# A change to a kernel

A Trainium2 kernel in raw Bass. Each change is traced through the code before it is run; then its result is given, and at the end why.

## The inputs

From the reference program:

~~~python
D_MODEL = 1024
BATCH = 1
SEQ = 512
DEPTH = 2
EPS = 1e-6
N_BRANCHES = 3
POOL_WINDOWS = (2, 4, 8, 16)
POOL_GROUP = 128
POOL_WIDTH = POOL_GROUP * len(POOL_WINDOWS)
SSM_GROUP = 16
SSM_GROUPS = 32
SSM_WIDTH = SSM_GROUP * SSM_GROUPS
SSM_STATE = 64
HEAD_DIM = 64
HEADS_PER_GROUP = 4
ATTN_PATTERNS = ((128, 1), (512, 4), (2048, 16))
ATTN_HEADS = HEADS_PER_GROUP * len(ATTN_PATTERNS)
ATTN_WIDTH = ATTN_HEADS * HEAD_DIM
ATTN_OUT = HEADS_PER_GROUP * HEAD_DIM
ATTN_BLOCK = 128
ROPE_THETA = 10000.0
IN_SPLITS = (POOL_WIDTH, SSM_WIDTH, ATTN_WIDTH, ATTN_WIDTH, ATTN_WIDTH, N_BRANCHES * D_MODEL)
IN_COLS = sum(IN_SPLITS)
PEER_HEADS = 8
PEER_NKEYS = 128
PEER_EXPERTS = PEER_NKEYS * PEER_NKEYS
PEER_QDIM = 256
PEER_TOPK = 16
PEER_CHUNK = 128
kernel_name = "hybrid_pool_s5_dilated_attn_peer"
F32 = jnp.float32
~~~

The reference program's inputs, by name, type and shape:

~~~text
x: float32 [1, 512, 1024]
positions: int32 [1, 512]
norm1_g: float32 [2, 1024]
w_in: float32 [2, 1024, 6400]
pool_w: float32 [2, 4, 128, 128]
pool_scale: float32 [2, 512]
pool_proj: float32 [2, 512, 1024]
ssm_a_re: float32 [2, 32, 64]
ssm_a_im: float32 [2, 32, 64]
ssm_log_dt: float32 [2, 32]
ssm_b_re: float32 [2, 32, 64, 16]
ssm_b_im: float32 [2, 32, 64, 16]
ssm_c_re: float32 [2, 32, 16, 64]
ssm_c_im: float32 [2, 32, 16, 64]
ssm_d: float32 [2, 512]
ssm_glu: float32 [2, 512, 1024]
ssm_proj: float32 [2, 512, 1024]
attn_proj: float32 [2, 256, 1024]
w_out: float32 [2, 1024, 1024]
norm2_g: float32 [2, 1024]
peer_wq: float32 [2, 1024, 2048]
peer_k1: float32 [2, 128, 128]
peer_k2: float32 [2, 128, 128]
peer_u: float32 [2, 16384, 1024]
peer_v: float32 [2, 16384, 1024]
final_g: float32 [1024]
~~~

## The kernel

This version passes the check below. Parts that the changes do not touch are left out, as marked.

~~~python
import math
from collections import deque
from contextlib import ExitStack
import numpy as np
import concourse.bass as bass
from concourse import mybir
F32 = mybir.dt.float32
I32 = mybir.dt.int32
U32 = mybir.dt.uint32
ALU = mybir.AluOpType
ACT = mybir.ActivationFunctionType
AX = mybir.AxisListType
P = 128
L = 512
D = 1024
DEPTH = 2
KD = D // P
NT = L // P
EPS = 1e-6
N = 256
STAGES = 2 * DEPTH
CH = N // 4
POOL_WINDOWS = (2, 4, 8, 16)
PAIRS = 16
HEAD = 64
SLOTS = 4
SCALE = HEAD ** -0.5
NEG = -1e30
LOWEST = -3.0e38
HIST = 16
BLK = 8 * P
RING = 6
PH = 8
TOPK = 16
NKEYS = 128
EXPERTS = NKEYS * NKEYS
PICKS = PH * TOPK
# ... lines 38 to 52 left out
class Steps:
    def __init__(self, eng, sem):
        self.eng, self.sem, self.n = eng, sem, 0
    def step(self, ins):
        ins.then_inc(self.sem, 1)
        self.n += 1
    def settle(self):
        if self.n:
            self.eng.wait_ge(self.sem, self.n)
# ... lines 62 to 115 stand in the diff
    return 2 * (T + 1) + (2 if T else 1)
def att_columns(T):
    w, near = (T + 1) * P, (2 if T else 1) * P
    return ((w, near), (0, w), (w + near, w))
CHAIN = {
# ... lines 121 to 124 left out
    "out": ("PE", "DVE", "ACT"), "wq": ("PE", "ACT"), "score": ("PE", "ACT"), "htok": ("PE", "ACT"), "top": ("DVE",),
    "settle": ("DVE", "ACT"), "angles": ("DVE", "ACT"), "masks": ("PE", "DVE"), "pa": ("DVE", "ACT"), "pb": ("DVE",), "pd": ("DVE",), "ptb": ("DVE",), "pca": ("DVE",),
    "ptab": ("DVE",), "tb": ("PE", "ACT"), "wt": ("PE", "ACT", "DVE"), "drain": ("DVE", "PE", "DVE"),
# ... lines 128 to 134 stand in the diff
    if eng == "PE":
        T = item[2] if kind in ("att_s", "att_p", "att_o") else 0
        return {"mean": (8, .43), "ssm_x": (8, .28), "ssm_y": (24, .28), "att_s": (1, .25 + .0017 * att_blocks(T) * 43), "att_p": (4, .28),
                "att_o": (att_blocks(T), .28), "mix": (2, .43), "glu_gate": (8, .43), "glu_val": (8, .43),
                "branch": (8 if item[-1] < 2 else 4, .43) if kind == "branch" else 0, "score": (4, .28), "htok": (4, .2),
                "tb": (4, .2), "wt": (16, .28), "masks": (2, .3), "drain": (8, .2), "final": (8, .4)}.get(kind, (16, .43))
# ... lines 141 to 151 left out
def prior(item):
    kind, u = item[0], item[1]
    end = lambda *it: (it, final_part(it[0]))
# ... lines 155 to 160 left out
    if kind == "ssm_x":
        ready = [end("ssm_u", u, item[2] // 2)] + ([end("inject", u)] if u % 2 else [])
# ... lines 163 to 167 left out
    if kind in ("ssm_u", "q", "k", "v", "pool_u"):
# ... lines 169 to 182 left out
    if kind in ("glu_gate", "glu_val"):
# ... lines 184 to 193 left out
    if kind == "score":
        if item[2] >= 4:
            return [end("wq", u, item[2]), end("top", 2 * u, item[2] - 4)]
        return [end("wq", u, item[2])] + ([end("top", 2 * u - 1, PH - 1)] if u else [])
    if kind == "top":
        return [end("score", u // 2, item[2])] + ([(("settle", u - 1, PH - 1), 0)] if u else [])
# ... lines 200 to 209 stand in the diff
    if kind == "tb":
        return [end("ptb", u)]
    if kind == "wt":
        return [end("pca", u), end("pd", u), end("ptb", u)]
    return []
# ... lines 215 to 227 stand in the diff
        return ("gate",) + item[1:], 2
    return item, freeing_part(item)
def ordinals(kinds):
    out = {}
    for item in ORDER:
        if item[0] in kinds:
# ... lines 234 to 241 left out
    for mm in range(4):
# ... lines 243 to 248 left out
PARS = ("tab0", "tb0", "tb1", "ca0", "ca1", "wt0", "tab1", "tb2", "tb3", "ca2", "ca3", "wt1")
def pieces_of(item):
    kind, u = item[0], item[1]
    if kind in ("ssm_u", "q", "k", "out", "pool_u"):
        return [(kind, 2 * item[2] + i) for i in range(2)]
    if kind == "v":
        return [("v", 2 * item[2] + i) for i in range(2)]
    if kind == "ssm_x":
        m = item[2]
        return ([("par", f"tab{m // 2}")] if m % 2 == 0 else []) + [("par", f"tb{m}")]
    if kind == "ssm_y":
        i = item[2]
        return [("par", f"ca{2 * i}"), ("par", f"ca{2 * i + 1}"), ("par", f"wt{i}")]
    if kind == "mix":
        return [("mix",)] if item[2] == 0 else []
    if kind in ("glu_gate", "glu_val"):
        return [(kind, item[2])]
    if kind == "branch":
        return [("branch", item[2], item[3])]
    if kind == "gate":
        return [("gate", 2 * item[2] + i, item[3]) for i in range(2)]
    if kind == "wq":
        return [("wq", 2 * item[2] + i) for i in range(2)]
    return []
def piece_list():
    out, at = [], {}
    for item in RING_UNITS:
# ... lines 276 to 279 left out
PIECE_LIST, PIECE_AT = piece_list()
# ... lines 281 to 293 left out
def make_plan():
# ... lines 295 to 301 left out
    def ready(keys, s):
        return all(k in done and done[k] < s for k in keys)
# ... lines 304 to 341 left out
    while at < len(order) or v < TILES * PICKS or any(queue.values()) or shut or finals:
        slot = {"u": None, "v": None, "PE": [], "ACT": [], "DVE": []}
        chosen = (("settle", u // PICKS, u % PICKS // TOPK), 1 if u % GROUP == GROUP - 1 else 0)
        htok = (("htok", u // PICKS // 2, u // PICKS % 2, 1), 1)
# ... lines 346 to 355 left out
        while finals and ready([(("drain", FINALS[finals[0]][0]), 2)] + prior(("final", finals[0])), s):
# ... lines 357 to 363 left out
        while at < len(order) and pe > 0:
# ... lines 365 to 373 left out
            if left is None:
                if not ready(prior(item), s):
# ... lines 376 to 383 stand in the diff
            k = min(left, max(1, math.ceil(pe / cost)))
            left -= k
# ... lines 386 to 421 left out
def trunk(nc, x_cm, positions, inv_freq, weights, keys, vecs, log_dt, ssm_bc, pool_edge, table_u, table_v, final_g, out_cm):
    par = nc.dram_tensor("ssm_par", (DEPTH * len(PARS) * P, BLK), F32)
    with ExitStack() as ctx:
        def sb(name, shape, dt=F32):
            return ctx.enter_context(nc.sbuf_tensor(name, shape, dt))
        def sem(name):
            return ctx.enter_context(nc.semaphore(name))
# ... lines 429 to 434 left out
        ident = sb("ident", [P, P])
# ... lines 436 to 445 left out
        pool_tail = sb("pool_tail", [P, 4, HIST])
# ... lines 447 to 449 left out
        hT = sb("hT", [P, KD, N])
        TEMP = 9536
        temp = sb("temp", [P, TEMP])
# ... lines 453 to 480 stand in the diff
        rstd = rms
# ... lines 482 to 532 left out
        ps = ctx.enter_context(nc.psum_tensor("ps", [P, 8, 512], F32))
        x_landed = [sem(f"x_landed{half}") for half in range(2)]
        pos_landed = sem("pos_landed")
        small_landed = sem("small_landed")
# ... lines 537 to 543 stand in the diff
        w_landed = [sem(f"w_landed{i}") for i in range(RING)]
        par_stored = [sem(f"par_stored_{n}") for n in PARS]
        bc_landed = sem("bc_landed")
        blocks_ready = sem("blocks_ready")
# ... lines 548 to 553 left out
        bbar_ready = sem("bbar_ready")
# ... lines 555 to 561 stand in the diff
        act_steps = sem("act_steps")
# ... lines 563 to 583 left out
        gate_used = sem("gate_used")
# ... lines 585 to 606 left out
        MASKED = ordinals(("att_s",))
        SOFT = ordinals(("att_e",))
# ... lines 609 to 614 stand in the diff
            return NORMS[("mean", u, which)] if u < STAGES else 2 * STAGES + which
# ... lines 616 to 622 stand in the diff
            sp.dma_start(xT[:, :, 0:N], x_cm[:, 0, :].rearrange("p (k t) -> p k t", t=N)).then_inc(x_landed[0], 16)
            sp.dma_start(vec[:], vecs).then_inc(small_landed, 16)
            sp.dma_start(fing[:], final_g).then_inc(small_landed, 16)
            sp.dma_start(edge[:].rearrange("p g t -> p (g t)"), pool_edge.broadcast_to([P, 4 * HIST])).then_inc(small_landed, 16)
            sp.dma_start(keysT[:], keys[0:P, :]).then_inc(keys_landed, 16)
            for c, (u, name, n) in enumerate(PIECE_LIST):
                layer = u // 2
                if c >= RING:
                    was_u, was, unit = PIECE_LIST[c - RING]
                    if was[0] == "par" and was[1].startswith("tab"):
                        sp.wait_ge(spun, SPUN[("ssm_x", was_u, 2 * int(was[1][3]) + 1)] + 1)
                    elif was[0] == "mix":
                        sp.wait_ge(tiles_done, MIX_END[was_u] + 1)
                    else:
                        sp.wait_ge(tiles_done, unit + 1)
                if name[0] == "par":
                    k = PARS.index(name[1])
                    sp.wait_ge(par_stored[k], (32 if name[1].startswith("tab") else 16) * (layer + 1))
                    sp.dma_start(ring[:, c % RING, :], par[bass.ts(layer * len(PARS) + k, P), :]).then_inc(w_landed[c % RING], 16)
# ... lines 642 to 647 left out
                if u % 2 == 1 and u + 1 < STAGES and name == ("wq", 15):
                    sp.wait_ge(tiles_done, UNIT[("score", u, PH - 1)] + 1)
                    sp.dma_start(keysT[:], keys[bass.ts(layer + 1, P), :]).then_inc(keys_landed, 16)
            for n, (_, t0, width) in enumerate(FINALS):
                sp.wait_ge(final_ready, n + 1)
                sp.dma_start(out_cm[:, t0 // N, :].rearrange("p (k t) -> p k t", t=N)[:, :, t0 % N:t0 % N + width],
                             hT[:, :, t0 % N:t0 % N + width]).then_inc(out_stored, 16)
            sp.wait_ge(out_stored, 16 * len(FINALS))
        first_v = vtok[:].rearrange("p t c -> p (t c)")
# ... lines 657 to 663 stand in the diff
            pool.dma_start(freq, inv_freq).then_inc(pos_landed, 16)
            for layer in range(DEPTH):
                for half in range(2):
                    pool.dma_start(log_in[64 * half:64 * half + 64, layer, :],
                                   log_dt[layer * 2 + half:layer * 2 + half + 1, :].broadcast_to([64, PAIRS])).then_inc(pos_landed, 16)
            pool.dma_start(bc_in.rearrange("p s g c -> p (s g c)"), ssm_bc[0:P, :]).then_inc(bc_landed, 16)
# ... lines 670 to 684 stand in the diff
                    part, cols = slice(64 * g, 64 * g + 64), slice(16 * g, 16 * g + 16)
# ... lines 686 to 689 left out
                pool.sem_inc(blocks_ready, 1)
            blocks(0)
            for i, step in ((0, 4), (1, 16)):
                st.step(pool.affine_select(out=residue[0:step, i, :].rearrange("p (m c) -> p m c", c=step),
                                           in_=residue[0:step, i, :].rearrange("p (m c) -> p m c", c=step),
                                           compare_op=ALU.not_equal, fill=1.0, base=0,
                                           pattern=[[0, P // step], [-1, step]], channel_multiplier=1))
# ... lines 697 to 699 left out
            st.step(pool.affine_select(out=mask_near[:, 0:P], in_=mask_near[:, 0:P], compare_op=ALU.is_ge, fill=NEG, base=0,
                                       pattern=[[1, P]], channel_multiplier=-1))
            st.step(pool.affine_select(out=mask_near[:, P:2 * P], in_=mask_near[:, P:2 * P], compare_op=ALU.is_ge, fill=NEG, base=0,
                                       pattern=[[-1, P]], channel_multiplier=1))
            st.settle()
            pool.sem_inc(masks_made, 1)
# ... lines 706 to 729 left out
                pool.wait_ge(tiles_done, UNIT[("wt", layer - 1, 3)] + 1)
# ... lines 731 to 734 left out
            pool.sem_inc(prep_over, 1)
# ... lines 736 to 751 left out
        def run_pe(pe):
            def need(item):
                for name in pieces_of(item):
                    c = PIECE_AT[(item[1], name)]
# ... lines 756 to 771 stand in the diff
                            end(mm)
                        yield
            def emit(item, part):
                kind, u = item[0], item[1]
                if kind == "drain":
                    tile = item[1]
                    pe.wait_ge(sum_joined, 2 * (tile + 1))
                    for c in range(8):
                        mm = pe.transpose(ps[:, 4 + 2 * (tile % 2) + c // 4, (c % 4) * P:(c % 4 + 1) * P],
                                          tile_sum[:, c * P:(c + 1) * P], ident[:])
                        yield
                    mm.then_inc(sum_turned, 1)
# ... lines 784 to 790 stand in the diff
                        if k == KD - 1:
# ... lines 792 to 823 stand in the diff
                    for tt in range(2):
                        for k in range(KD):
                            mm = pe.matmul(ps[:, b, tt * 256:(tt + 1) * 256], hT[:, k, tt * P:(tt + 1) * P],
# ... lines 827 to 830 left out
                elif kind == "ssm_x":
                    m = item[2]
                    pe.wait_ge(u_copied, 2 * u + m // 2 + 1)
                    name = ("par", f"tb{m}")
# ... lines 835 to 841 stand in the diff
                elif kind == "ssm_y":
                    i = item[2]
                    pe.wait_ge(spun, SPUN[("ssm_x", u, 2 * i + 1)] + 1)
                    for mm_ in range(2):
                        for a in range(4):
                            dst = ps[:, b, mm_ * N + a * CH:mm_ * N + (a + 1) * CH]
                            ca = lambda s: piece(u, ("par", f"ca{2 * i + mm_}"), a * 256 + s * P, P)
                            pe.matmul(dst, ca(0), state[:, mm_, 0, a, 0:CH], start=True, stop=False)
# ... lines 850 to 856 stand in the diff
                            yield
                elif kind == "att_s":
                    _, _, T, h, g = item
# ... lines 860 to 863 left out
                    width = att_columns(T)[g][1]
                    end(pe.matmul(ps[:, b, 0:width], query, kT[part_, m, first:first + width], start=True, stop=True))
                    yield
                elif kind == "att_p":
                    _, _, T, h, part_ = item
                    pe.wait_ge(weigh_ready, SOFT[("att_e", u, T, h)] + 1)
# ... lines 870 to 875 left out
                elif kind == "att_o":
                    _, _, T, h = item
                    pe.wait_ge(p_copied, TURNED[("att_p", u, T, h, att_parts(T) - 1)] + 1)
                    pe.wait_ge(v_ready, 3 * (u + 1))
                    blocks = [(1, t) for t in range(T + 1)] + ([(0, T - 1)] if T else []) + [(0, T)] + [(2, t) for t in range(T + 1)]
                    dst = ps[HEAD * (h % 2):HEAD * (h % 2) + HEAD, b, 0:P]
# ... lines 882 to 946 left out
                elif kind == "tb":
                    _, layer, m, half = item
                    pe.wait_ge(tb_ready, layer + 1)
                    for j in range(4):
                        pair, s = 4 * m + 2 * half + j // 2, j % 2
# ... lines 952 to 956 left out
                elif kind == "wt":
# ... lines 958 to 960 left out
                    for a in range(4):
                        pair = 4 * m + a
# ... lines 963 to 972 left out
            def sum_pick(v):
                tile, k = v // PICKS, v % PICKS
                pe.wait_ge(diag_ready, PE_TURN[v] + 1)
# ... lines 976 to 981 stand in the diff
                mm.then_inc(v_free[v % NV], 1)
# ... lines 983 to 996 left out
        def run_act(act):
            st = Steps(act, act_steps)
            def done_unit(item):
                act.wait_ge(tiles_done, UNIT[item] + 1)
                return bank(item)
            def squares(u, n):
# ... lines 1003 to 1006 left out
            def emit(item, part):
# ... lines 1008 to 1014 left out
                        act.wait_ge(tiles_done, UNIT[("htok", u - 1, 1, 1)] + 1)
                    yield from squares(u, norm_of(u, 0))
                elif kind == "final":
                    tile, t0, width = FINALS[u]
                    if part == 0:
                        act.wait_ge(x_home, 2 * (tile + 1))
                        if u == 0:
                            act.wait_ge(tiles_done, len(RING_UNITS))
                        else:
                            act.wait_ge(out_stored, 16 * u)
                        for i in range(4):
                            act.activation(hT[:, 2 * i:2 * i + 2, t0 % N:t0 % N + width], xT[:, 2 * i:2 * i + 2, t0:t0 + width],
                                           ACT.Square).then_inc(squares_done, 1)
                            yield
                    else:
                        act.wait_ge(final_mean, u + 1)
                        act.wait_ge(normed, 9 * (2 * STAGES + u))
                        act.activation(rms[:, 0:width], ps[:, u, 0:width], ACT.Sqrt, bias=eps[:, 0:1]).then_inc(root_done, 1)
                        yield
                elif kind == "mean":
                    b = done_unit(item)
                    if NORMS[item]:
                        act.wait_ge(normed, 9 * NORMS[item])
                    act.activation(rms[:], ps[:, b, 0:N], ACT.Sqrt, bias=eps[:, 0:1]).then_inc(root_done, 1)
                    act.wait_ge(root_done, NORMS[item] + 1)
                    act.sem_inc(bank_free[b], 1)
# ... lines 1041 to 1051 stand in the diff
                            yield
                    act.wait_ge(u_copied, 2 * u + i + 1)
# ... lines 1054 to 1061 stand in the diff
                            src = ps[32 * j:32 * j + 32, b, :].rearrange("p (m a c) -> p m a c", m=2, a=4)[:, :, a, :]
                            ins = act.activation(dst, src, ACT.Gelu_apprx_tanh)
                            if a == 3 and j == 3:
                                ins.then_inc(y_gelu, 1)
                            yield
                    act.wait_ge(y_gelu, 2 * u + i + 1)
                    act.sem_inc(bank_free[b], 1)
                elif kind in ("q", "k"):
# ... lines 1070 to 1073 left out
                    for q in range(4):
                        to, at = slice(32 * q, 32 * q + 32), 32 * (q ^ 1)
                        ins = act.activation(turn_s[to, :], ps[at:at + 32, b, :], ACT.Copy, scale=1.0 if q % 2 else -1.0)
                        if q == 3:
                            ins.then_inc(swapped, 1)
# ... lines 1079 to 1086 left out
                elif kind == "att_e":
                    n = SOFT[item]
                    act.wait_ge(masked, 4 * (n + 1))
                    width = att_blocks(item[2]) * P
# ... lines 1091 to 1154 left out
                        act.wait_ge(tiles_done, UNIT[("score", u, h - 2)] + 1)
# ... lines 1156 to 1186 left out
                elif kind == "settle":
                    h = item[2]
                    act.wait_ge(shifted, PH * u + h + 1)
                    gate = gates[:, u % 2, h * TOPK:(h + 1) * TOPK]
# ... lines 1191 to 1204 left out
                elif kind == "tb":
                    _, layer, m, half = item
# ... lines 1207 to 1210 left out
                    act.copy(tb_stage[:, m, 512 * half:512 * half + 512], ps[:, b, :]).then_inc(tb_copied, 1)
                    act.wait_ge(tb_copied, n + 1)
                    act.sem_inc(bank_free[b], 1)
                    yield
                elif kind == "wt":
# ... lines 1216 to 1222 stand in the diff
                        dst = wt_stage[32 * i:32 * i + 32, m // 2, 512 * (m % 2):512 * (m % 2) + 512].rearrange("p (a w) -> p a w", a=4)
                        src = ps[0:32, b, :].rearrange("p (a w) -> p a w", a=4)
                        ins = act.copy(dst[:, :, 32 * i + 32:P], src[:, :, 32:P - 32 * i])
                        if i == 2:
                            ins.then_inc(wt_copied, 1)
# ... lines 1228 to 1256 left out
        def run_dve(dve):
            st = Steps(dve, dve_steps)
            ts = Steps(dve, top_steps)
            def done_unit(item):
                dve.wait_ge(tiles_done, UNIT[item] + 1)
                return bank(item)
# ... lines 1263 to 1407 left out
                    dve.wait_ge(tiles_done, UNIT[("wt", layer - 1, 3)] + 1)
# ... lines 1409 to 1451 left out
            def spin(item):
# ... lines 1453 to 1492 left out
                    dve.wait_ge(tiles_done, UNIT[("ssm_y", u, m // 2 - 1)] + 1)
# ... lines 1494 to 1516 left out
                dve.sem_inc(spun, 1)
                yield
            def inject(u):
# ... lines 1520 to 1533 left out
                st.step(dve.tensor_tensor(injected[:, 1, :], injected[:, 1, :], injected[:, 3, :], ALU.add))
# ... lines 1535 to 1551 stand in the diff
                yield
                st.settle()
                st.step(dve.tensor_tensor(sum_a[:, 2:4, 7:E], sum_b[:, 2:4, 7:E], sum_b[:, 2:4, 3:E - 4], ALU.add))
# ... lines 1555 to 1559 left out
                of = (sum_a, sum_b, sum_a, sum_b)
                if u % 2 == 0:
                    for g in range(4):
                        head = of[g][:, g, HIST:2 * HIST]
                        st.step(dve.tensor_tensor(head, head, edge[:, g, :], ALU.mult))
# ... lines 1565 to 1571 stand in the diff
                    yield
# ... lines 1573 to 1584 left out
            def angles():
# ... lines 1586 to 1588 left out
                st.link(dve.tensor_scalar(angle, angle, freq, None, ALU.mult))
                yield
# ... lines 1591 to 1600 stand in the diff
                    st.step(dve.tensor_tensor(mask[:, (NT - 1) * P:], mask[:, (NT - 1) * P:], mask_near[:, P:2 * P], ALU.add))
# ... lines 1602 to 1607 stand in the diff
                full = (lambda s: scores_a[:, h % 4, s * NKEYS:(s + 1) * NKEYS]) if tile % 2 == 0 else (lambda s: scores_b[:, 2 * h + s, :])
                top = lambda s, half: topv[:, s * TOPK + 8 * half:s * TOPK + 8 * half + 8]
                index = lambda s, half: topi[:, s * TOPK + 8 * half:s * TOPK + 8 * half + 8]
# ... lines 1611 to 1622 left out
                dve.sem_inc(topped, 1)
# ... lines 1624 to 1672 left out
            def settle(tile, h):
                n, cols = PH * tile + h, slice(h * TOPK, (h + 1) * TOPK)
                hs, hk = head_s[:, cols], head_k[:, 2 * h * TOPK:2 * (h + 1) * TOPK]
                ts.settle()
                dve.tensor_scalar(gates[:, tile % 2, cols], hs, hs[:, 0:1], None, ALU.subtract).then_inc(shifted, 1)
                yield
                ts.step(dve.scalar_tensor_tensor(expert_f[:, cols], hk[:, 0:TOPK], float(NKEYS), hk[:, TOPK:2 * TOPK], ALU.mult, ALU.add))
                yield
                ts.settle()
                if tile >= 2:
                    last = PICKS * (tile - 2) + TOPK * (h + 1) - 1
                    dve.wait_ge(v_landed[last % NV], 16 * (last // NV + 1))
                dve.tensor_scalar(expert[:, tile % 2, cols], expert_f[:, cols], float(tile // NT * EXPERTS), None,
                                  ALU.add).then_inc(picks_ready, 1)
                yield
            def scale(t0, width, n, gain):
# ... lines 1689 to 1692 left out
                for k in range(KD):
                    dve.scalar_tensor_tensor(hT[:, k, t0 % N:t0 % N + width], xT[:, k, t0:t0 + width], gain[:, k:k + 1],
                                             rstd[:, 0:width], ALU.mult, ALU.mult).then_inc(normed, 1)
                    yield
            def emit(item, part):
# ... lines 1698 to 1703 left out
                elif kind == "final":
                    _, t0, width = FINALS[u]
                    yield from scale(t0, width, 2 * STAGES + u, fing)
                    dve.wait_ge(normed, 9 * (2 * STAGES + u + 1))
                    dve.sem_inc(final_ready, 1)
                elif kind == "ssm_x":
                    yield from spin(item)
                elif kind == "inject":
                    yield from inject(u)
                elif kind in ("q", "k"):
                    b, i, n, t0 = done_unit(item), item[2], ROPED[item], N * (u % 2)
# ... lines 1715 to 1722 stand in the diff
                    st.step(dve.tensor_tensor(two(turn_c), two(ps[:, b, :]), over(cosT), ALU.mult))
                    yield
                    st.step(dve.tensor_tensor(two(turn_s), two(turn_s), over(sinT), ALU.mult))
                    yield
                    st.settle()
                    dve.sem_inc(bank_free[b], 1)
                    dve.tensor_tensor(dst, two(turn_c), two(turn_s), ALU.add).then_inc(roped, 1)
                    yield
                elif kind == "att_s":
                    _, _, T, h, g = item
# ... lines 1733 to 1736 left out
                    if g == 0:
                        dve.wait_ge(roped, 6 * (u + 1))
                        if n:
                            prev = [it for it, i in SOFT.items() if i == n - 1][0]
                            dve.wait_ge(tiles_done, UNIT[("att_p",) + prev[1:] + (att_parts(prev[2]) - 1,)] + 1)
                        st.settle()
                    first, width = att_columns(T)[g]
                    mask = (mask_near[:, 2 * P - width:], mask4[:, NT * P - width:], mask16[:, NT * P - width:])[g]
# ... lines 1745 to 1778 left out
                    dve.wait_ge(tiles_done, UNIT[("branch", u, mm, br)] + 1)
# ... lines 1780 to 1876 left out
            def weigh(g):
                tile, k = g * GROUP // PICKS, g * GROUP % PICKS
                h = k // TOPK
                dve.wait_ge(exp_gate, PH * tile + h + 1)
                share = gate_r[:, h:h + 1]
                if k % TOPK == 0:
                    st.link(dve.reciprocal(share, gate_s[:, tile % 2, h:h + 1]))
                dve.wait_ge(gelued, g + 1)
                dve.scalar_tensor_tensor(w_st[:, g % 3, :], gelu_st[:, g % 3, :], share, gates[:, tile % 2, k:k + GROUP], ALU.mult,
                                         ALU.mult).then_inc(weighed, 1)
# ... lines 1887 to 1994 left out
~~~

## The check

Each version is built for the chip and then run in the instruction-level simulator with its race detector on. The run must end, and the outputs must be finite and agree with the reference within bounds. A version can fail by a data race, a semaphore race, a deadlock, NaN or inf, wrong values, a read of memory that it has not written, or a refusal by the build. The simulator fills memory that was never written with NaN and refuses most reads of bytes that still belong to an earlier tile. The race detector takes semaphore waits and drains, with what follows from them, as order. Queue order serves between TensorE's matmuls and transposes, except in the row-tile case below; on another engine it does not order a compute instruction's write after an earlier compute instruction's read, whatever the distance. It also counts as data races, when nothing orders them, two engines on one PSUM bank and 32-partition quadrant, reads included; two matmuls from different row tiles of one tiling mode into one bank and quadrant; and two Pool instructions in which different Q7 cores both read or both write the same 16 partitions, the cores being counted from each operand's start partition. A wait on an engine's compute instruction covers its earlier compute instructions. Most reads of SBUF or PSUM bytes last written under another tensor's name are refused, padding included.

## Change 1, to the kernel above

~~~diff
--- before.py
+++ after.py
@@ -62,54 +62,44 @@
     def link(self, ins):
         self.step(ins)
         self.settle()
-def first_order():
-    out = [("squares", 0, 0), ("mean", 0, 0), ("angles", 0)]
-    out += [(kind, 0) for kind in ("pa", "pb", "pd", "ptb", "pca", "ptab")]
-    out += [("ssm_u", 0, 0), ("ssm_u", 0, 1)]
-    out += [("q", 0, 0), ("q", 0, 1), ("q", 0, 2), ("k", 0, 0), ("k", 0, 1), ("k", 0, 2)]
-    out += [("masks", 0)]
-    weigh = [[("tb", 0, m, 0), ("tb", 0, m, 1)] for m in range(4)] + [[("wt", 0, m)] for m in range(4)]
-    att = [(T, h) for T in range(2) for h in range(SLOTS)]
-    fill = [[("v", 0, i) for i in range(3)], weigh[0] + weigh[1], weigh[2] + weigh[3] + weigh[4] + weigh[5],
-            weigh[6] + weigh[7], [("ssm_x", 0, 0), ("ssm_x", 0, 1)], [("ssm_y", 0, 0)], [("ssm_x", 0, 2), ("ssm_x", 0, 3)],
-            [("ssm_y", 0, 1)]]
-    out += attention_order(0, att, fill)
-    out += [("pool_u", 0, 0), ("pool_u", 0, 1), ("windows", 0), ("glu_gate", 0, 0), ("glu_val", 0, 0), ("glu_gate", 0, 1),
-            ("glu_val", 0, 1), ("mix", 0, 0), ("mix", 0, 1)]
-    out += [(kind, 1) for kind in ("pa", "pb", "pd", "ptb", "pca", "ptab")]
-    later = [("tb", 1, m, half) for m in range(4) for half in range(2)] + [("wt", 1, m) for m in range(4)]
-    return out + merge_order(0, later) + query_order(0)
+def stage_order(u):
+    pair = lambda mm, b: [("branch", u, mm, b), ("gate", u, mm, b)]
+    prep = lambda layer: [(kind, layer) for kind in ("pa", "pb", "pd", "ptb", "pca", "ptab")] if u == 0 else []
+    weigh = lambda layer: [("tb", layer, m, half) for m in range(4) for half in range(2)] + [("wt", layer, m) for m in range(4)]
+    out = [("squares", u, 0), ("mean", u, 0), ("pool_u", u, 0)] + ([] if u else [("angles", 0)])
+    out += [("pool_u", u, 1), ("windows", u)] + prep(0) + ([("inject", u)] if u % 2 else [])
+    out += [(kind, u, i) for kind in ("q", "k") for i in range(3)] + ([] if u else [("masks", 0)]) + [("v", u, 0)]
+    att = [(2 * (u % 2) + T, h) for T in range(2) for h in range(SLOTS)]
+    fill = [[("v", u, 1), ("v", u, 2)], [("mix", u, 0), ("mix", u, 1)] + pair(0, 0), pair(1, 0), pair(2, 0), pair(3, 0)]
+    if u == 0:
+        fill += [[("ssm_u", u, 0), ("ssm_u", u, 1)], weigh(0)[:8], weigh(0)[8:10]]
+    else:
+        fill += [[("ssm_u", u, 0)], [("ssm_u", u, 1)], []]
+    out += attention_order(u, att, fill) + prep(1)
+    out += [("ssm_x", u, 0), ("ssm_x", u, 1)] + pair(0, 2) + [("ssm_y", u, 0), ("ssm_x", u, 2), ("ssm_x", u, 3)]
+    out += ([] if u else weigh(0)[10:]) + pair(1, 2) + [("ssm_y", u, 1)] + pair(2, 2)
+    out += [(kind, u, i) for i in range(2) for kind in ("glu_gate", "glu_val")] + pair(3, 2)
+    for mm in range(4):
+        out += pair(mm, 1)
+    return out + ([] if u else weigh(1)) + [("out", u, i) for i in range(4)] + [("mean", u, 1)] + query_order(u)
 def attention_order(u, att, fill):
     out = []
     for n, (T, h) in enumerate(att):
         out += [("att_s", u, T, h, g) for g in range(3)] + [("att_e", u, T, h)]
+        out += fill[n][:1]
         if n:
             out.append(("att_o", u) + att[n - 1])
-        out += fill[n]
+        out += fill[n][1:]
         out += [("att_p", u, T, h, part) for part in range(att_parts(T))]
     return out + [("att_o", u) + att[-1]]
-def merge_order(u, later=()):
+def query_order(u):
     out = []
-    for mm in range(4):
-        for b in range(3):
-            out += [("branch", u, mm, b), ("gate", u, mm, b)]
-    return out + [("out", u, i) for i in range(4)] + list(later) + [("mean", u, 1)]
-def query_order(u):
-    out = [("htok", u, 0, 0), ("htok", u, 0, 1)]
     for h in range(PH):
         out += [("wq", u, h), ("score", u, h), ("top", 2 * u, h), ("settle", 2 * u, h)]
+        out += [("htok", u, 0, 0), ("htok", u, 0, 1)] if h == 0 else []
     for h in range(PH):
         out += [("top", 2 * u + 1, h), ("settle", 2 * u + 1, h)]
     return out + [("htok", u, 1, 0), ("htok", u, 1, 1)]
-def stage_order(u):
-    out = [("squares", u, 0), ("mean", u, 0), ("ssm_u", u, 0), ("ssm_u", u, 1)]
-    out += [("inject", u)] if u % 2 else []
-    out += [(kind, u, i) for kind in ("q", "k", "v") for i in range(3)]
-    att = [(2 * (u % 2) + T, h) for T in range(2) for h in range(SLOTS)]
-    fill = [[("ssm_x", u, 0), ("ssm_x", u, 1)], [("ssm_y", u, 0)], [("ssm_x", u, 2), ("ssm_x", u, 3)], [("ssm_y", u, 1)],
-            [("pool_u", u, 0), ("pool_u", u, 1), ("windows", u)], [("glu_gate", u, 0), ("glu_val", u, 0)],
-            [("glu_gate", u, 1), ("glu_val", u, 1)], [("mix", u, 0), ("mix", u, 1)]]
-    return out + attention_order(u, att, fill) + merge_order(u) + query_order(u)
 def att_parts(T):
     return -(-att_blocks(T) // 4)
 def att_blocks(T):
@@ -128,7 +118,7 @@
     "final": ("ACT", "PE", "ACT", "DVE"),
 }
 FINALS = ((TILES - 3, 0, N), (TILES - 2, N, P), (TILES - 1, N + P, P))
-RINGED = ("mean", "ssm_u", "ssm_x", "ssm_y", "q", "k", "v", "att_s", "att_p", "att_o", "pool_u", "mix", "glu_gate", "glu_val",
+RINGED = ("masks", "mean", "ssm_u", "ssm_x", "ssm_y", "q", "k", "v", "att_s", "att_p", "att_o", "pool_u", "mix", "glu_gate", "glu_val",
           "branch", "gate", "out", "wq", "score", "htok", "tb", "wt")
 def weight_of(item, part):
     kind, eng = item[0], CHAIN[item[0]][part]
@@ -200,10 +190,12 @@
     if kind == "settle":
         return [end("top", u, item[2])]
     if kind == "pa":
-        return [end("wt", u - 1, 3)] if u else []
+        return []
     if kind == "pb":
         return [end("pa", u)]
-    if kind in ("pd", "ptab"):
+    if kind == "pd":
+        return [end("pb", u)] + ([end("wt", u - 1, 3)] if u else [])
+    if kind == "ptab":
         return [end("pb", u)]
     if kind in ("ptb", "pca"):
         return [end("pd", u)]
@@ -215,13 +207,16 @@
 def freeing_part(item):
     return {"q": 2, "k": 2, "mean": 1, "gate": 2, "out": 1, "wt": 2}.get(item[0], 1)
 def whole_order():
-    out = first_order()
-    for u in range(1, STAGES):
-        out += stage_order(u)
-    return out
+    return [item for u in range(STAGES) for item in stage_order(u)]
 ORDER = whole_order()
 RING_UNITS = [item for item in ORDER if item[0] in RINGED]
 UNIT = {item: n for n, item in enumerate(RING_UNITS)}
+EARLY = UNIT[("mean", 0, 1)]
+BANK = [n % (8 if n < EARLY else 4) for n in range(len(RING_UNITS))]
+BANK_USES = [BANK[:n].count(BANK[n]) for n in range(len(RING_UNITS))]
+BANK_TOTAL = [BANK.count(b) for b in range(8)]
+def bank_before(n):
+    return max((m for m in range(n) if BANK[m] == BANK[n]), default=None)
 def bank_holder(n):
     item = RING_UNITS[n]
     if item[0] == "branch":
@@ -376,8 +371,8 @@
                     break
                 if not ready(ring_holders(item), s):
                     break
-                if item in UNIT and UNIT[item] >= 4:
-                    if not ready([bank_holder(UNIT[item] - 4)], s):
+                if item in UNIT and bank_before(UNIT[item]) is not None:
+                    if not ready([bank_holder(bank_before(UNIT[item]))], s):
                         break
                 left = weight_of(item, 0)[0]
             cost = weight_of(item, 0)[1]
@@ -453,28 +448,28 @@
         def tcut(at, n):
             assert at + n <= TEMP, (at, n)
             return temp[:, at:at + n]
-        qT = tcut(0, 1536).rearrange("p (m t) -> p m t", t=N)
         merged = tcut(0, 2048).rearrange("p (m t) -> p m t", t=N)
         qh = tcut(0, 1024).rearrange("p (i s t) -> p i s t", i=2, s=2)
-        u4 = tcut(1536, 1024).rearrange("p (g c) -> p g c", c=CH)
-        pool_in = tcut(1536, 4 * (HIST + N)).rearrange("p (g t) -> p g t", g=4)
-        ssmT = tcut(2624, 1024).rearrange("p (m t) -> p m t", t=N)
-        sig = tcut(2624, 1024).rearrange("p (i t) -> p i t", t=2 * N)
-        turn_c = tcut(3648, 512)
-        turn_s = tcut(4160, 512)
-        rate = tcut(6336, 256).rearrange("p (a c) -> p a c", c=CH)
-        rot = tcut(6848, 1024).rearrange("p (i t) -> p i t", t=N)
-        state = tcut(7872, 2 * 2 * 4 * (CH + 1)).rearrange("p (i s a c) -> p i s a c", i=2, s=2, a=4)
-        srow = tcut(3648, 1280)
-        pT = tcut(4928, 1280)
-        weigh_d = tcut(6208, P)
-        glu_sigmoid = tcut(6336, 512)
-        gated = tcut(3648, 512)
-        mixT = tcut(6848, 1024).rearrange("p (g t) -> p g t", t=N)
-        sum_b = tcut(6848, 1088).rearrange("p (g t) -> p g t", g=4)
-        gluT = tcut(7936, 1024).rearrange("p (m t) -> p m t", t=N)
-        sum_a = tcut(7936, 1088).rearrange("p (g t) -> p g t", g=4)
-        attnT = tcut(9024, 512).rearrange("p (m t) -> p m t", t=N)
+        pool_in = tcut(0, 4 * (HIST + N)).rearrange("p (g t) -> p g t", g=4)
+        sum_a = tcut(1088, 1088).rearrange("p (g t) -> p g t", g=4)
+        sig = tcut(2048, 1024).rearrange("p (i t) -> p i t", t=2 * N)
+        attnT = tcut(3072, 512).rearrange("p (m t) -> p m t", t=N)
+        qT = tcut(3584, 1536).rearrange("p (m t) -> p m t", t=N)
+        gated = tcut(3584, 512)
+        rate = tcut(4096, 256).rearrange("p (a c) -> p a c", c=CH)
+        glu_sigmoid = tcut(4352, 512)
+        sum_b = tcut(5120, 1088).rearrange("p (g t) -> p g t", g=4)
+        mixT = tcut(5120, 1024).rearrange("p (g t) -> p g t", t=N)
+        u4 = tcut(5120, 1024).rearrange("p (m a c) -> p m a c", a=4, c=CH)
+        srow = tcut(6208, 1280)
+        rot = tcut(6208, 1024).rearrange("p (i t) -> p i t", t=N)
+        gluT = tcut(6208, 1024).rearrange("p (m t) -> p m t", t=N)
+        turn_c = tcut(7488, 512)
+        turn_s = tcut(8000, 512)
+        pT = tcut(7488, 1280)
+        weigh_d = tcut(8768, P)
+        state = tcut(7232, 2 * 2 * 4 * (CH + 1)).rearrange("p (i s a c) -> p i s a c", i=2, s=2, a=4)
+        ssmT = tcut(8272, 1024).rearrange("p (m t) -> p m t", t=N)
         log_in = sb("log_in", [P, DEPTH, PAIRS])
         stats = sb("stats", [P, 8, 8])
         rms = sb("rms", [P, N])
@@ -537,7 +532,6 @@
         keys_landed = sem("keys_landed")
         consts = sem("consts")
         masks_made = sem("masks_made")
-        modmask_done = sem("modmask_done")
         masks_ready = sem("masks_ready")
         angle_ready = sem("angle_ready")
         rope_ready = sem("rope_ready")
@@ -555,7 +549,7 @@
         poles_angle = sem("poles_angle")
         poles_sincos = sem("poles_sincos")
         tiles_done = sem("tiles_done")
-        bank_free = [sem(f"bank_free{i}") for i in range(4)]
+        bank_free = [sem(f"bank_free{i}") for i in range(8)]
         squares_done = sem("squares_done")
         root_done = sem("root_done")
         normed = sem("normed")
@@ -609,6 +603,7 @@
         TURNED = ordinals(("att_p",))
         ATT_O = ordinals(("att_o",))
         GATES = ordinals(("gate",))
+        LAST_GATE = [max(n for it, n in GATES.items() if it[1] == u) for u in range(STAGES)]
         SPUN = ordinals(("ssm_x",))
         NORMS = ordinals(("mean",))
         def norm_of(u, which):
@@ -616,7 +611,7 @@
         def wait_summed(eng, v):
             eng.wait_ge(v_free[v % NV], v // NV + 1)
         def bank(item):
-            return UNIT[item] % 4
+            return BANK[UNIT[item]]
         def piece(u, name, at, n):
             return ring[:, PIECE_AT[(u, name)] % RING, at:at + n]
         def run_sp(sp):
@@ -657,7 +652,7 @@
         posi = first_v[:, 0:512].bitcast(I32)
         angle, turns, ang_c, wrap = (first_v[:, 512 * i:512 * i + 512] for i in range(1, 5))
         freq = first_v[:, 2560:2561]
-        residue = first_v[:, 2561:2561 + 2 * P].rearrange("p (i c) -> p i c", i=2)
+        residue = tcut(9024, 2 * P).rearrange("p (i c) -> p i c", i=2)
         def run_pool(pool):
             st = Steps(pool, pool_steps)
             pool.dma_start(posi, positions.broadcast_to([P, L])).then_inc(pos_landed, 16)
@@ -670,15 +665,16 @@
             st.step(pool.memset(mean_ones[:], 1.0 / D))
             st.step(pool.memset(eps[:], EPS))
             st.step(pool.memset(ident[:], 0.0))
+            st.settle()
+            st.step(pool.affine_select(out=ident[:], in_=ident[:], compare_op=ALU.not_equal, fill=1.0, base=0,
+                                       pattern=[[-1, P]], channel_multiplier=1))
+            st.settle()
+            pool.sem_inc(consts, 1)
             st.step(pool.memset(residue[0:16, :, :], 0.0))
             st.step(pool.memset(b_blk, 0.0))
             st.step(pool.memset(c_blk, 0.0))
             st.step(pool.memset(wt_stage, 0.0))
             st.settle()
-            st.step(pool.affine_select(out=ident[:], in_=ident[:], compare_op=ALU.not_equal, fill=1.0, base=0,
-                                       pattern=[[-1, P]], channel_multiplier=1))
-            st.settle()
-            pool.sem_inc(consts, 1)
             def blocks(layer):
                 pool.wait_ge(bc_landed, 16 * (layer + 1))
                 for g in range(2):
@@ -756,16 +752,18 @@
                     pe.wait_ge(w_landed[c % RING], 16 * (c // RING + 1))
             def unit(item):
                 n = UNIT[item]
-                if n >= 4:
-                    pe.wait_ge(bank_free[n % 4], n // 4)
+                if BANK_USES[n]:
+                    pe.wait_ge(bank_free[BANK[n]], BANK_USES[n])
                 need(item)
-                return n % 4
+                return BANK[n]
             def end(mm):
                 mm.then_inc(tiles_done, 1)
-            def dense(item, b, names, src, rows_n=8, width=N):
+            def dense(item, b, names, src, rows_n=8, width=N, norm=None):
                 u = item[1]
                 for i, name in enumerate(names):
                     for k in range(rows_n):
+                        if norm is not None and i == 0:
+                            pe.wait_ge(normed, 9 * norm + k + 2)
                         mm = pe.matmul(ps[:, b, i * width:(i + 1) * width], piece(u, name, k * P, P), src[:, k, :],
                                        start=(k == 0), stop=(k == rows_n - 1))
                         if i == len(names) - 1 and k == rows_n - 1:
@@ -784,7 +782,7 @@
                     return
                 if kind == "final":
                     t0, width = FINALS[u][1] % N, FINALS[u][2]
-                    pe.wait_ge(bank_free[u], len([n for n in UNIT.values() if n % 4 == u]))
+                    pe.wait_ge(bank_free[u], BANK_TOTAL[u])
                     pe.wait_ge(squares_done, 4 * (2 * STAGES + u + 1))
                     for k in range(KD):
                         mm = pe.matmul(ps[:, u, 0:width], mean_ones[:], hT[:, k, t0:t0 + width], start=(k == 0), stop=(k == KD - 1))
@@ -792,32 +790,34 @@
                             mm.then_inc(final_mean, 1)
                         yield
                     return
+                b = unit(item)
                 if kind == "masks":
                     pe.wait_ge(masks_made, 1)
                     for i, step in ((0, 4), (1, 16)):
-                        mm = pe.matmul(ps[:, 4 + i, 0:P], residue[0:step, i, :], residue[0:step, i, :], start=True, stop=True)
-                        yield
-                    mm.then_inc(modmask_done, 1)
-                    return
-                b = unit(item)
-                if kind == "mean":
+                        mm = pe.matmul(ps[:, b, i * P:(i + 1) * P], residue[0:step, i, :], residue[0:step, i, :], start=True, stop=True)
+                        if i == 1:
+                            end(mm)
+                        yield
+                elif kind == "mean":
                     if NORMS[item] == 0:
                         pe.wait_ge(consts, 1)
-                    pe.wait_ge(squares_done, 4 * (NORMS[item] + 1))
                     for k in range(KD):
+                        if k % 2 == 0:
+                            pe.wait_ge(squares_done, 4 * NORMS[item] + k // 2 + 1)
                         mm = pe.matmul(ps[:, b, 0:N], mean_ones[:], hT[:, k, :], start=(k == 0), stop=(k == KD - 1))
                         if k == KD - 1:
                             end(mm)
                         yield
+                elif item == ("pool_u", u, 0):
+                    yield from dense(item, b, pieces_of(item), hT, norm=norm_of(u, 0))
                 elif kind in ("ssm_u", "q", "k", "pool_u"):
                     pe.wait_ge(normed, 9 * (norm_of(u, 0) + 1))
                     yield from dense(item, b, pieces_of(item), hT)
                 elif kind == "out":
-                    pe.wait_ge(gate_used, GATES[("gate", u, 3, 2)] + 1)
+                    pe.wait_ge(gate_used, LAST_GATE[u] + 1)
                     yield from dense(item, b, pieces_of(item), merged)
                 elif kind == "wq":
-                    pe.wait_ge(normed, 9 * (norm_of(u, 1) + 1))
-                    yield from dense(item, b, pieces_of(item), hT)
+                    yield from dense(item, b, pieces_of(item), hT, norm=norm_of(u, 1) if item[2] == 0 else None)
                 elif kind == "v":
                     pe.wait_ge(normed, 9 * (norm_of(u, 0) + 1))
                     names = pieces_of(item)
@@ -835,7 +835,7 @@
                     for s in range(2):
                         for a in range(4):
                             mm = pe.matmul(ps[:, b, s * N + a * CH:s * N + (a + 1) * CH], piece(u, name, a * 256 + s * P, P),
-                                           u4[:, 4 * m + a, :], start=True, stop=True)
+                                           u4[:, m, a, :], start=True, stop=True)
                             if s == 1 and a == 3:
                                 end(mm)
                             yield
@@ -850,7 +850,7 @@
                             yield
                             pe.matmul(dst, ca(1), state[:, mm_, 1, a, 0:CH], start=False, stop=False)
                             yield
-                            mm = pe.matmul(dst, piece(u, ("par", f"wt{i}"), mm_ * 512 + a * P, P), u4[:, 8 * i + 4 * mm_ + a, :],
+                            mm = pe.matmul(dst, piece(u, ("par", f"wt{i}"), mm_ * 512 + a * P, P), u4[:, 2 * i + mm_, a, :],
                                            start=False, stop=True)
                             if mm_ == 1 and a == 3:
                                 end(mm)
@@ -976,6 +976,9 @@
                 pe.wait_ge(v_landed[v % NV], 16 * (v // NV + 1))
                 if k == 0 and tile >= 2:
                     pe.wait_ge(x_home, 2 * (tile - 1))
+                elif k == 0:
+                    for b in range(4 + 2 * tile, 6 + 2 * tile):
+                        pe.wait_ge(bank_free[b], BANK_TOTAL[b])
                 for half in range(2):
                     mm = pe.matmul(ps[:, 4 + 2 * (tile % 2) + half, :], diag[:, PE_TURN[v] % DIAGS, :],
                                    rows_v[:, v % NV, half * 512:(half + 1) * 512], start=(k == 0), stop=(k == PICKS - 1))
@@ -1041,11 +1044,9 @@
                     yield
                 elif kind == "ssm_u":
                     b, i = done_unit(item), item[2]
-                    if u and i == 0:
-                        act.wait_ge(tiles_done, UNIT[("mix", u - 1, 1)] + 1)
                     for a in range(4):
                         for j in range(4):
-                            ins = act.copy(u4[32 * j:32 * j + 32, :, :].rearrange("p (m a) c -> p m a c", a=4)[:, 2 * i:2 * i + 2, a, :],
+                            ins = act.copy(u4[32 * j:32 * j + 32, 2 * i:2 * i + 2, a, :],
                                            ps[32 * a:32 * a + 32, b, :].rearrange("p (m c j) -> p m c j", m=2, j=4)[:, :, :, j])
                             if a == 3 and j == 3:
                                 ins.then_inc(u_copied, 1)
@@ -1054,8 +1055,6 @@
                     act.sem_inc(bank_free[b], 1)
                 elif kind == "ssm_y":
                     b, i = done_unit(item), item[2]
-                    if u and i == 0:
-                        act.wait_ge(gate_used, GATES[("gate", u - 1, 3, 2)] + 1)
                     for j in range(4):
                         for a in range(4):
                             dst = ssmT[32 * a:32 * a + 32, 2 * i:2 * i + 2, :].rearrange("p m (c j) -> p m c j", j=4)[:, :, :, j]
@@ -1216,7 +1215,7 @@
                     _, layer, m = item
                     b = done_unit(item)
                     if layer == 0 and m == 0:
-                        act.wait_ge(consts, 1)
+                        act.wait_ge(blocks_ready, 1)
                     if layer:
                         act.wait_ge(par_stored[6 * (m // 2) + 5], 16 * layer)
                     for i in range(3):
@@ -1535,17 +1534,15 @@
                 yield
             def windows(u):
                 dve.wait_ge(pool_copied, 2 * (u + 1))
-                if u:
-                    dve.wait_ge(tiles_done, UNIT[("out", u - 1, 0)] + 1)
-                E = HIST + N
+                E, pooling = HIST + N, pool_in
                 st.settle()
                 if u % 2:
-                    st.link(dve.tensor_copy(pool_in[:, :, 0:HIST], pool_tail[:]))
+                    st.link(dve.tensor_copy(pooling[:, :, 0:HIST], pool_tail[:]))
                 else:
-                    st.step(dve.memset(pool_in[:, :, 0:HIST], 0.0))
-                    st.link(dve.tensor_copy(pool_tail[:], pool_in[:, :, N:E]))
-                yield
-                st.step(dve.tensor_tensor(sum_a[:, :, 1:E], pool_in[:, :, 1:E], pool_in[:, :, 0:E - 1], ALU.add))
+                    st.step(dve.memset(pooling[:, :, 0:HIST], 0.0))
+                    st.link(dve.tensor_copy(pool_tail[:], pooling[:, :, N:E]))
+                yield
+                st.step(dve.tensor_tensor(sum_a[:, :, 1:E], pooling[:, :, 1:E], pooling[:, :, 0:E - 1], ALU.add))
                 yield
                 st.settle()
                 st.step(dve.tensor_tensor(sum_b[:, 1:4, 3:E], sum_a[:, 1:4, 3:E], sum_a[:, 1:4, 1:E - 2], ALU.add))
@@ -1565,7 +1562,7 @@
                         yield
                     st.settle()
                 for g, win in enumerate(POOL_WINDOWS):
-                    ins = dve.scalar_tensor_tensor(pool_in[:, g, HIST:E], of[g][:, g, HIST:E], 1.0 / win, pool_in[:, g, HIST:E],
+                    ins = dve.scalar_tensor_tensor(pooling[:, g, HIST:E], of[g][:, g, HIST:E], 1.0 / win, pooling[:, g, HIST:E],
                                                    ALU.mult, ALU.subtract)
                     if g == 3:
                         ins.then_inc(pooled, 1)
@@ -1591,10 +1588,10 @@
                 yield from reduce_angle(angle, turns, ang_c, wrap)
                 dve.sem_inc(angle_ready, 1)
             def masks():
-                dve.wait_ge(modmask_done, 1)
+                b = done_unit(("masks", 0))
                 for i, mask in enumerate((mask4, mask16)):
-                    for b in range(NT):
-                        st.step(dve.tensor_scalar(mask[:, b * P:(b + 1) * P], ps[:, 4 + i, 0:P], -1.0, -NEG, ALU.add, ALU.mult))
+                    for t in range(NT):
+                        st.step(dve.tensor_scalar(mask[:, t * P:(t + 1) * P], ps[:, b, i * P:(i + 1) * P], -1.0, -NEG, ALU.add, ALU.mult))
                         yield
                 st.settle()
                 for i, mask in enumerate((mask4, mask16)):
@@ -1602,6 +1599,7 @@
                     yield
                 st.settle()
                 dve.sem_inc(masks_ready, 1)
+                dve.sem_inc(bank_free[b], 1)
             def pick_head(tile, h):
                 u = tile // 2
                 dve.wait_ge(scored, PH * u + h + 1)
@@ -1715,8 +1713,6 @@
                     dst = qT[:, 2 * i:2 * i + 2, :] if kind == "q" else kT[:, 2 * i:2 * i + 2, t0:t0 + N]
                     if n == 0:
                         dve.wait_ge(rope_ready, 1)
-                    if kind == "q" and i == 0 and u:
-                        dve.wait_ge(tiles_done, UNIT[("score", u - 1, PH - 1)] + 1)
                     two = lambda v: v.rearrange("p (m t) -> p m t", m=2)
                     over = lambda v: v[:, t0:t0 + N].unsqueeze(1).broadcast_to([P, 2, N])
                     dve.wait_ge(swapped, n + 1)
~~~

### Trace

1. Hunks in order.
 - `stage_order` now builds every stage. Pool work comes first, ssm_x/ssm_y follow attention, branches run 0, 2, 1, and `htok` moves behind the first query head. "masks" joins RINGED.
 - `prior`: pa loses its wait on `wt`; pd gains it.
 - BANK, BANK_USES and BANK_TOTAL: eight banks before `("mean",0,1)`, four after.
 - `temp` is carved anew; `modmask_done` goes; `bank_free` has 8.
 - `residue` moves from vtok to temp 9024..9280.
 - Pool raises `consts` before the larger memsets; `wt` on ACT waits `blocks_ready`.
 - PE: finer waits on `normed` and `squares_done`; masks in a ring bank; u4 in 4-D; `LAST_GATE`; a bank wait in `sum_pick`.
 - Removed waits: ssm_u on mix(u-1), ssm_y on gate(u-1), windows on out(u-1), q on score(u-1).

2. Temp in columns: merged 0..2048, qh 0..1024, pool_in 0..1088, sum_a 1088..2176, sig 2048..3072, attnT 3072..3584, qT 3584..5120 with gated 3584..4096, rate 4096..4352 and glu_sigmoid 4352..4864 over it. Then sum_b, mixT and u4 from 5120 (to 6208, 6144, 6144), srow 6208..7488 with rot and gluT to 7232, turn_c 7488, turn_s 8000..8512, pT 7488..8768, weigh_d 8768..8896, state 7232..8272, ssmT 8272..9296. The total stays 9536.

3. Does the removed windows wait matter? sum_a covers merged 1088..2048, read by PE in out(u-1). Windows keeps `dve.wait_ge(pool_copied, 2 * (u + 1))`. That follows an ACT drain of a pool_u tile, whose PE matmuls come after out(u-1). The Trainium skill states that matmuls start and complete in program order, so the tile count covers the earlier reads. Ordered.

4. Does dropping ssm_u's wait let u4 overwrite mixT? In stage 0, fill[4] holds branch(3,0), the last reader of mixT; ssm_u is fill[5]. ACT's `done_unit(item)` for ssm_u covers that branch. Stage u's sum_b over the old u4 is covered by the same pool_u tile. Closed.

5. ssm_y's wait guarded sig against ssmT. Now sig ends at 3072 and ssmT starts at 8272. What ssmT does overlap (turn_s, pT, weigh_d) was read for att_o or roping before this tile. The q wait guarded qh under qT; qh now sits at 0..1024, away from 3584.

6. Gates now run inside attention, while qT is live. gated covers qT's first two m rows, which group 0 of later att_s would read. Only branch 0 runs there. Whether gate 0 writes merged directly is in omitted lines; merged must be initialised by the first branch, and 0 is first in both orders. Branches 2 and 1 come after the last att_o. No printed fault. Merged itself overlaps pool_in: gate(0,0) follows branch(0,0), which follows mix(1), the last reader of pool_in.

7. turn_s, written by ACT, overlaps state 8000..8272. In an odd stage, inject on DVE precedes q, but ACT does not wait for it. Does inject read state? In the old layout gluT at 7936 and sum_b at 6848..7936 overlaid state 7872..8912 between stage 0's spin and stage 1's inject, so the carried state had to be held elsewhere. PE's own state reads are covered by the q tile. Closed on that evidence.

8. State 7232 also overlaps srow and pT. Spin follows the ssm_x tile, which follows the last att_o. rot and gluT share 6208: the glu tiles follow ssm_y(1), which waits for spun. qT written over gated in the next stage: out waited on `gate_used` at LAST_GATE, and q's tile follows out. All ordered.

9. v(0,0) now drains before attention, over angle's columns in vtok. Its drain lines are omitted. The q and k swaps reuse turn_s, which DVE reads until roped, and roping waits `rope_ready`; ACT's later swaps must follow roped. A missing order cannot be shown.

10. PSUM. A unit waits `bank_free[BANK[n]]` for BANK_USES[n] earlier uses; first uses need none. Masks takes its bank by `unit(item)` and DVE frees it after `st.settle()`. Its two matmuls write columns 0..128 and 128..256 of one bank. Their K is 4 and 16, both from partition 0, so one row tile; `start=True` on the second clears bits only, and neither accumulates further. Picks for tile 0 wait for the totals of banks 4, 5 and tile 1 for 6, 7. Later tiles wait `x_home`.

11. Finer waits. normed has nine steps: one reciprocal, then k=0..7. `9 * norm + k + 2` gives 2 for k=0 and 9 for k=7. squares_done: k=0,1 need 1, k=6,7 need 4; each step covers two rows, as the final's printed squares do. Later wq heads run behind the first head's waits.

12. Pool constants: mean_ones, eps and ident settle before the select, then `consts`. wt_stage's memset settles before `blocks(0)`, which ends in `sem_inc(blocks_ready, 1)`; the ACT wait for that closes the wt case. Residue's memset settles before its selects, and `masks_made` still follows them.

13. Deadlock. In stage 0, prep(1) precedes wt(0,2) and wt(0,3), yet pd(1) needs `end("wt", 0, 3)`, a DVE part. If the planner held its DVE queue strictly at a blocked head, spin would sit behind pd, ssm_y behind spin, and wt behind ssm_y: a cycle. The queue's rule is in omitted lines. score(h) needing only top(h-4) shows PE passing unfinished DVE items; that does not settle order inside the queue. The emitted DVE wait on `("wt", layer - 1, 3)` stands late in the preparation code, which fits pd rather than pa. Moving the prior from pa to pd matches that place.

14. Ring pieces: wt0 needs wt(0,0) and wt(0,1), in fill[7], before ssm_y(0). wt1 needs wt(0,2) and wt(0,3), before ssm_y(1). Those wt units need no ring pieces, so SP stalling on `par_stored` does not stop them. Spin's wait on ssm_y(0) for m=2 still points backwards.

15. The printed lines give no certain fault. Riskiest new access is turn_s, pT and state sharing 7232..8768, closed by PE order through `tiles_done`. The remaining doubt is the planner's handling of pd(1). A pass is forecast, with deadlock the next likeliest.

Verdict before the run: it passes the check (chance of passing: 63 in 100).

### Result

The version passed the check. It also gave the right result on a Trainium2 chip.

## Why change 1 passed

A near version deadlocked:

~~~text
DeadlockException: Deadlock detected!
simulate(): machine quiescent with 9 timeline(s) still parked — deadlock:
  Core 0: PE is stuck at I-17327 (EventSemaphore, just before kernel.py:788): bank_free0 (Sem140) is 115 and must be >= 130. Everything found on this core that adds to it has run; DVE I-30723 (EventSemaphore, just before kernel.py:1581) is the last in program order.
  Core 0: ACT is stuck at I-22262 (EventSemaphore, just before kernel.py:1035): final_mean (Sem207) is 0 and must be >= 1. PE I-17335 (Matmult, kernel.py:788) would add 1, but comes 8 instructions after I-17327, where PE is stuck; 2 more instructions would add to it.
[cut]
~~~

From that version to this one:

~~~diff
--- before.py
+++ after.py
@@ -783,5 +783,5 @@
                 if kind == "final":
                     t0, width = FINALS[u][1] % N, FINALS[u][2]
-                    pe.wait_ge(bank_free[u], len([n for n in UNIT.values() if n % 4 == u]))
+                    pe.wait_ge(bank_free[u], BANK_TOTAL[u])
                     pe.wait_ge(squares_done, 4 * (2 * STAGES + u + 1))
                     for k in range(KD):
~~~

A place that this change can break, as the near version shows, is the bookkeeping of `bank_free`. Before the change, unit n used bank n % 4, so counting units with `n % 4 == u` gave the exact number of frees of bank u. Now `BANK` sends units before `EARLY` to n % 8.

The printed orders put 123 ring units before `("mean", 0, 1)`. Among them, 4, 12, ..., 116, which is 15 units, satisfy n % 4 == 0 but sit in bank 4. Their frees raise `bank_free[4]`, never `bank_free[0]`.

The near version kept the old count in the wait of "final". PE needed 130 on `bank_free0`, which stood at 115 with every increment found already run. The gap, 130 − 115, is those 15 units. ACT was parked on `final_mean`, which PE would have raised 8 instructions later, so that wait is only a consequence.

The passing version waits for `BANK_TOTAL[u]`, counted from the `BANK` list by which `unit` chooses banks, so the value can be met and still covers every drain. The old expression was right in the kernel before the change because all units had four banks there.

The deciding rule comes from the code: a semaphore wait must not exceed the increments that exist. The message confirms it.

The trace in hindsight. The forecast was right. Step 5's list of what ssmT overlaps is incomplete: `residue` at 9024..9280 also lies under ssmT (8272..9296). That overlap is harmless, because PE reads `residue` in the masks tile, which comes before the ssm_y tile that ACT waits for. Step 10 came nearest: it checked `BANK_USES` for ring units and `BANK_TOTAL` for the picks of tiles 0 and 1, banks 4 to 7. It did not test the wait of "final", which the near version shows to be the fatal one, so the pass was not closed there.

The pass settles step 13's doubt: the planner is not blocked by pd(1). It also settles, for this run, the orders left open in steps 6 and 9. Steps 6, 9 and 13 rested on left-out lines, and step 7 on inference from the older layout.

To carry over. When units are redistributed over more PSUM banks, recount every wait on a per-bank free semaphore from the new mapping, including end-of-kernel waits that count units by an old modulus.
